# A change to a kernel

A Trainium2 kernel in Tile. Each change is traced through the code before it is run; then its result is given, and at the end why.

## The inputs

From the reference program:

~~~python
D_MODEL = 1024
BATCH = 1
SEQ = 512
DEPTH = 1
CHUNK = 64
QUERY_BLOCK = 128
HEAD_DIM = 64
SB_HEADS = 8
RW_HEADS = 8
BRANCH_WIDTH = 512
N_BRANCHES = 2
DECAY_LORA = 64
ICLR_LORA = 64
GATE_LORA = 160
D_FF = 2816
CONV_WIDTH = 3
NORM_EPS = 1e-6
GN_EPS = 64e-5
SB_COLS = 3 * BRANCH_WIDTH
RW_COLS = 3 * BRANCH_WIDTH + DECAY_LORA + ICLR_LORA + GATE_LORA
GATE_COLS = N_BRANCHES * D_MODEL
IN_COLS = SB_COLS + RW_COLS + GATE_COLS
kernel_name = "stickbreak_rwkv7_gated_hybrid"
_drawn_inputs = setup_inputs
def setup_inputs(seed: int = 0) -> dict:
    key = jax.random.key(seed)
    ks = jax.random.split(key, 26)
    L = DEPTH
    def nrm(k, shape, scale):
        return scale * jax.random.normal(k, shape, jnp.float32)
    def gain(k, shape):
        return 1.0 + 0.02 * jax.random.normal(k, shape, jnp.float32)
    return {
        "x": jax.random.normal(ks[0], (BATCH, SEQ, D_MODEL), jnp.float32),
        "attn_norm_g": gain(ks[1], (L, D_MODEL)),
        "w_in": nrm(ks[2], (L, D_MODEL, IN_COLS), D_MODEL ** -0.5),
        "q_norm_g": gain(ks[3], (L, HEAD_DIM)),
        "k_norm_g": gain(ks[4], (L, HEAD_DIM)),
        "rwkv_shift_mu": jax.random.uniform(ks[5], (L, RW_COLS), jnp.float32),
        "decay_base": jax.random.uniform(ks[6], (L, BRANCH_WIDTH), jnp.float32, minval=-6.0, maxval=1.0),
        "decay_up": nrm(ks[7], (L, DECAY_LORA, BRANCH_WIDTH), 0.5 * DECAY_LORA ** -0.5),
        "iclr_base": jax.random.uniform(ks[8], (L, BRANCH_WIDTH), jnp.float32, minval=-1.0, maxval=1.0),
        "iclr_up": nrm(ks[9], (L, ICLR_LORA, BRANCH_WIDTH), 0.5 * ICLR_LORA ** -0.5),
        "out_gate_up": nrm(ks[10], (L, GATE_LORA, BRANCH_WIDTH), GATE_LORA ** -0.5),
        "key_k": 0.85 + 0.02 * jax.random.normal(ks[11], (L, BRANCH_WIDTH), jnp.float32),
        "key_a": gain(ks[12], (L, BRANCH_WIDTH)),
        "bonus_rk": nrm(ks[13], (L, RW_HEADS, HEAD_DIM), 0.1),
        "group_norm_w": gain(ks[14], (L, BRANCH_WIDTH)),
        "group_norm_b": nrm(ks[15], (L, BRANCH_WIDTH), 0.02),
        "branch_gate_b": nrm(ks[16], (L, N_BRANCHES, D_MODEL), 0.02),
        "w_branch": nrm(ks[17], (L, N_BRANCHES, BRANCH_WIDTH, D_MODEL), BRANCH_WIDTH ** -0.5),
        "w_out": nrm(ks[18], (L, D_MODEL, D_MODEL), D_MODEL ** -0.5),
        "ffn_norm_g": gain(ks[19], (L, D_MODEL)),
        "w_ffn_up": nrm(ks[20], (L, D_MODEL, 2 * D_FF), D_MODEL ** -0.5),
        "ffn_conv_w": nrm(ks[21], (L, CONV_WIDTH, 2 * D_FF), CONV_WIDTH ** -0.5),
        "ffn_conv_b": nrm(ks[22], (L, 2 * D_FF), 0.02),
        "w_ffn_down": nrm(ks[23], (L, D_FF, D_MODEL), D_FF ** -0.5),
    }
def setup_inputs(seed=0):
    import zlib
    import numpy as np
    out = dict(_drawn_inputs(seed))
    spreads = {}
    factors = {'attn_norm_g': 3.549,
     'q_norm_g': 200.0,
     'k_norm_g': 200.0,
     'decay_up': 7.688,
     'key_k': 200.0,
     'key_a': 8.0,
     'group_norm_w': 185.15,
     'group_norm_b': 191.933,
     'branch_gate_b': 8.0,
     'ffn_norm_g': 21.847,
     'ffn_conv_b': 22.493}
    for name, (base, spread) in spreads.items():
        noise = np.random.default_rng([zlib.crc32(name.encode()), seed]).standard_normal(out[name].shape)
        drawn = base * np.exp(spread * noise) if base else spread * noise
        out[name] = __import__('jax').numpy.asarray(drawn.astype(out[name].dtype))
    for name, factor in factors.items():
        out[name] = (out[name] * factor).astype(out[name].dtype)
    return out
~~~

## The kernel

This version passes the check below.

~~~python
import math
from contextlib import ExitStack
import concourse.bass as bass
import concourse.tile as tile
from concourse import mybir
from concourse._compat import with_exitstack
F32 = mybir.dt.float32
F32R = mybir.dt.float32r
BF16 = mybir.dt.bfloat16
AF = mybir.ActivationFunctionType
ALU = mybir.AluOpType
PSUM = bass.MemoryType.PSUM
DRAM = bass.MemoryType.DRAM
P = 128
D = 1024
T = 512
KT = D // P
BW = 512
DFF = 2816
NFF = DFF // P
SBC = 3 * BW
RWC = 3 * BW + 64 + 64 + 160
GOFF = SBC + RWC
CH = 64
NC = T // CH
GAM = math.exp(-0.5)
NORM_EPS = 1e-6
GN_EPS = 64e-5
NEG = -1.0e30
_SPEC = [("ag", 8), ("fg", 8), ("mu", 15), ("db", 4), ("ib", 4), ("keyk", 4), ("keya", 4), ("rk", 4),
         ("gw", 4), ("gb", 4), ("bg", 16), ("cw0", 44), ("cw1", 44), ("cw2", 44), ("cb", 44),
         ("qg", 1), ("kg", 1)]
VOFF = {}
_o = 0
for _n, _w in _SPEC:
    VOFF[_n] = _o
    _o += _w
NVEC = _o
_ORDER = mybir.DependencyInfo(mybir.DependencyClass.NoSync, mybir.DependencyReason.DATA)
SET_LE = "natural_log_exp_and_others"
SET_SG = "sigmoid_and_others"
SET_SI = "silu_and_others"
@with_exitstack
def hybrid_block(ctx: ExitStack, tc: tile.TileContext, xT, w_in, vecs, decay_up, iclr_up, out_gate_up,
                 w_branch, w_out, w_up, w_down, out):
    nc = tc.nc
    V, A, G, PE = nc.vector, nc.scalar, nc.gpsimd, nc.tensor
    state = {"load": None, "members": [], "funcs": ()}
    def load_set(name, funcs):
        ld = A.preload_act_table_set(name)
        for m in state["members"]:
            tc.add_manual_dep(ld.ins, m.name, _ORDER, reason="table set order")
        state["load"], state["members"], state["funcs"] = ld, [], funcs
    def act(o, i, func, **kw):
        ins = A.activation(o, i, func, **kw)
        if func in (AF.Exp, AF.Ln, AF.Sigmoid, AF.Tanh, AF.Silu):
            assert func in state["funcs"], func
            tc.add_manual_dep(ins.ins, state["load"].ins.name, _ORDER, reason="table set order")
            state["members"].append(ins.ins)
        return ins
    def f(ap):
        return ap.bitcast(F32)
    cpool = ctx.enter_context(tc.tile_pool(name="const", bufs=1))
    keep = ctx.enter_context(tc.tile_pool(name="keep", bufs=1))
    wpool = ctx.enter_context(tc.tile_pool(name="w", bufs=2))
    dram = ctx.enter_context(tc.tile_pool(name="dram", bufs=2, space=DRAM))
    psd = ctx.enter_context(tc.tile_pool(name="psd", bufs=2, space=PSUM))
    vec = cpool.tile([P, NVEC], F32, name="vec")
    A.dma_start(vec, vecs)
    ident = cpool.tile([P, P], F32, name="ident")
    ones = cpool.tile([P, P], F32, name="ones")
    bo = cpool.tile([P, P], F32, name="bo")
    cen = cpool.tile([P, P], F32, name="cen")
    id2 = cpool.tile([P, CH], F32, name="id2")
    maskq = cpool.tile([P, P], F32, name="maskq")
    ntri = cpool.tile([P, P], F32R, name="ntri")
    none_ = cpool.tile([P, P], F32R, name="none")
    idb = cpool.tile([P, P], BF16, name="idb")
    mskb = cpool.tile([P, P], BF16, name="mskb")
    rst = cpool.tile([P, T], F32, name="rst")
    eps_n = cpool.tile([P, 1], F32, name="eps_n")
    eps_g = cpool.tile([P, 1], F32, name="eps_g")
    tmpc = keep.tile([P, P], F32, tag="rs2", name="tmpc")
    V.memset(ones, 1.0)
    V.memset(eps_n, NORM_EPS)
    V.memset(eps_g, GN_EPS)
    G.memset(ident, 0.0)
    G.affine_select(out=ident, in_=ident, compare_op=ALU.not_equal, fill=1.0, base=0,
                    pattern=[[-1, P]], channel_multiplier=1)
    V.memset(bo, 0.0)
    V.memset(bo[0:64, 0:64], 1.0)
    V.memset(bo[64:128, 64:128], 1.0)
    V.scalar_tensor_tensor(cen, bo, -1.0 / 64.0, ident, op0=ALU.mult, op1=ALU.add)
    V.tensor_copy(id2[0:64], ident[0:64, 0:64])
    V.tensor_copy(id2[64:128], ident[64:128, 64:128])
    V.memset(maskq, 1.0)
    for half in range(2):
        rows = slice(64 * half, 64 * half + 64)
        G.affine_select(out=maskq[rows, 0:64], in_=maskq[rows, 0:64], compare_op=ALU.is_ge, fill=0.0,
                        base=0, pattern=[[1, 64]], channel_multiplier=-1)
        G.affine_select(out=maskq[rows, 64:128], in_=maskq[rows, 64:128], compare_op=ALU.is_gt, fill=0.0,
                        base=0, pattern=[[1, 64]], channel_multiplier=-1)
    V.memset(tmpc, -1.0)
    V.tensor_copy(none_, tmpc)
    G.affine_select(out=tmpc, in_=tmpc, compare_op=ALU.is_ge, fill=0.0, base=0,
                    pattern=[[-1, P]], channel_multiplier=1)
    V.tensor_copy(ntri, tmpc)
    V.tensor_copy(idb, ident)
    mz = keep.tile([P, P], F32, tag="rs2", name="mz")
    V.memset(mz, 0.0)
    G.affine_select(out=mz, in_=mz, compare_op=ALU.is_gt, fill=NEG, base=0,
                    pattern=[[1, P]], channel_multiplier=-1)
    V.tensor_copy(mskb, mz)
    V.memset(rst, 1.0)
    V.memset(rst.rearrange("p (c t) -> p c t", t=CH)[:, :, CH - 1 : CH], 0.0)
    def vcol(n, i=0, w=1):
        return vec[:, VOFF[n] + i : VOFF[n] + i + w]
    mu1 = cpool.tile([P, 15], F32, name="mu1")
    V.tensor_scalar(mu1, vcol("mu", 0, 15), -1.0, 1.0, op0=ALU.mult, op1=ALU.add)
    ndb = cpool.tile([P, 8], F32, name="ndb")
    V.tensor_scalar(ndb, vcol("db", 0, 8), -1.0, None, op0=ALU.mult)
    ka1 = cpool.tile([P, 4], F32, name="ka1")
    V.tensor_scalar(ka1, vcol("keya", 0, 4), -1.0, 1.0, op0=ALU.mult, op1=ALU.add)
    qg8 = cpool.tile([P, 1], F32, name="qg8")
    V.tensor_scalar(qg8, vcol("qg"), 0.125, None, op0=ALU.mult)
    lup = cpool.tile([P, BW], F32, name="lup")
    ogu0 = cpool.tile([P, BW], F32, name="ogu0")
    ogu1 = cpool.tile([32, BW], F32, name="ogu1")
    A.dma_start(lup[0:64], decay_up)
    A.dma_start(lup[64:128], iclr_up)
    A.dma_start(ogu0, out_gate_up[0:128])
    A.dma_start(ogu1, out_gate_up[128:160])
    def load_w(src, nk):
        raw = wpool.tile([P, KT, P], F32, tag="wraw", name="wraw")
        nc.sync.dma_start(raw[:, 0:nk], src.rearrange("(k p) c -> p k c", p=P))
        hi = wpool.tile([P, KT, P], F32R, tag="whi", name="whi")
        lo = wpool.tile([P, KT, P], F32R, tag="wlo", name="wlo")
        A.copy(hi[:, 0:nk], raw[:, 0:nk])
        V.tensor_tensor(lo[:, 0:nk], raw[:, 0:nk], f(hi[:, 0:nk]), op=ALU.subtract)
        return hi, lo
    def split(hi, lo, src):
        A.copy(hi, src)
        V.tensor_tensor(lo, src, f(hi), op=ALU.subtract)
    def mm3(ps, w, acts, first=True, last=True):
        hi, lo = w
        n = len(acts)
        for k, (ah, al) in enumerate(acts):
            PE.matmul(ps, hi[:, k, :], ah, start=(first and k == 0), stop=False)
            PE.matmul(ps, hi[:, k, :], al, start=False, stop=False)
            PE.matmul(ps, lo[:, k, :], ah, start=False, stop=(last and k == n - 1))
    def bank(pool=None, tag="pd"):
        return (pool or psd).tile([P, T], F32, tag=tag, name=tag)
    hhi = keep.tile([P, KT, T], F32R, tag="hhi", name="hhi")
    hlo = keep.tile([P, KT, T], F32R, tag="hlo", name="hlo")
    load_set(SET_LE, (AF.Exp, AF.Ln))
    def inv_rms_bcast(rs, tmp, tiles, pool):
        acc = pool.tile([P, T], F32, tag="ssa", name="ssa")
        for k, t_ in enumerate(tiles):
            if k == 0:
                act(acc, t_, AF.Square)
            else:
                sq = pool.tile([P, T], F32, tag="ssq", name="ssq", bufs=2)
                act(sq, t_, AF.Square)
                V.tensor_tensor(acc, acc, sq, op=ALU.add)
        ps = bank()
        PE.matmul(ps, ones, acc, start=True, stop=True)
        act(tmp, ps, AF.Ln, scale=1.0 / D, bias=eps_n)
        act(rs, tmp, AF.Exp, scale=-0.5)
    with tc.tile_pool(name="p0", bufs=1) as p0:
        xt = p0.tile([P, KT, T], F32, name="xt")
        for k in range(0, KT, 2):
            nc.sync.dma_start(xt[:, k : k + 2], xT[k * P : (k + 2) * P].rearrange("(k p) t -> p k t", p=P))
        rs = p0.tile([P, T], F32, name="rs")
        tmp0 = p0.tile([P, T], F32, name="tmp0")
        inv_rms_bcast(rs, tmp0, [xt[:, k] for k in range(KT)], p0)
        for k in range(KT):
            hr = p0.tile([P, T], F32, tag="hr", name="hr", bufs=3)
            V.scalar_tensor_tensor(hr, xt[:, k], vcol("ag", k), rs, op0=ALU.mult, op1=ALU.mult)
            split(hhi[:, k], hlo[:, k], hr)
    h_acts = [(hhi[:, k], hlo[:, k]) for k in range(KT)]
    def project(c0):
        w = load_w(w_in[:, c0 : c0 + P], KT)
        ps = bank()
        mm3(ps, w, h_acts)
        return ps
    def shift_evac(dst, ps, mi, n=P):
        act(dst[0:n], ps[0:n], AF.Identity, scale=mu1[0:n, mi : mi + 1])
        V.scalar_tensor_tensor(dst[0:n, 1:T], ps[0:n, 0 : T - 1], vcol("mu", mi)[0:n], dst[0:n, 1:T],
                               op0=ALU.mult, op1=ALU.add)
    wal = keep.tile([P, T], F32, tag="rs2", name="wal")
    gl0 = cpool.tile([P, T], F32, name="gl0")
    gl1 = cpool.tile([32, T], F32, name="gl1")
    load_set(SET_SG, (AF.Sigmoid, AF.Tanh))
    RW0 = SBC
    ps = project(RW0 + 3 * BW)
    shift_evac(wal, ps, 12)
    act(wal[0:64], wal[0:64], AF.Tanh)
    ps = project(RW0 + 3 * BW + 128)
    shift_evac(gl0, ps, 13)
    act(gl0, gl0, AF.Sigmoid)
    ps = project(RW0 + 3 * BW + 256)
    shift_evac(gl1, ps, 14, 32)
    act(gl1, gl1, AF.Sigmoid)
    load_set(SET_LE, (AF.Exp, AF.Ln))
    o_sb = [keep.tile([P, T], F32, tag=f"o{i}", name=f"o{i}") for i in range(4)]
    o_rw = [keep.tile([P, T], F32, tag=f"o{i + 4}", name=f"o{i + 4}") for i in range(4)]
    ph1 = ExitStack()
    atp = ph1.enter_context(tc.tile_pool(name="at", bufs=1))
    rwp = ph1.enter_context(tc.tile_pool(name="rw", bufs=1))
    psr = ph1.enter_context(tc.tile_pool(name="psr", bufs=3, space=PSUM))
    psz = ph1.enter_context(tc.tile_pool(name="psz", bufs=2, space=PSUM))
    pso = ph1.enter_context(tc.tile_pool(name="pso", bufs=1, space=PSUM))
    TT = rwp.tile([64, 16, 64], F32, name="TT")
    G.memset(TT[32:64, :, 0:32], 0.0)
    def tmp(i):
        return rwp.tile([P, T], F32, tag=f"t{i}", name=f"t{i}")
    def rw_prep(p):
        d = {}
        pk = project(RW0 + BW + p * P)
        k = tmp(0)
        shift_evac(k, pk, 4 + p)
        pr_ = project(RW0 + p * P)
        r = tmp(1)
        shift_evac(r, pr_, p)
        pv = project(RW0 + 2 * BW + p * P)
        ARV = rwp.tile([P, NC, 3, CH], F32, tag="ARV", name="ARV", bufs=2)
        BK = rwp.tile([P, NC, 2, CH], F32, tag="BK", name="BK", bufs=1)
        vv = ARV[:, :, 2, :]
        pvc = pv.rearrange("p (c t) -> p c t", t=CH)
        act(vv, pvc, AF.Identity, scale=mu1[:, 8 + p : 9 + p])
        mv = vcol("mu", 8 + p)
        V.scalar_tensor_tensor(vv[:, :, 1:CH], pvc[:, :, 0 : CH - 1], mv, vv[:, :, 1:CH],
                               op0=ALU.mult, op1=ALU.add)
        V.scalar_tensor_tensor(vv[:, 1:NC, 0:1], pvc[:, 0 : NC - 1, CH - 1 : CH], mv, vv[:, 1:NC, 0:1],
                               op0=ALU.mult, op1=ALU.add)
        sic = rwp.tile([P, 2, T], F32, tag="sic", name="sic")
        for j in range(2):
            pl = bank(psr, "pr")
            PE.matmul(pl, lup[64 * j : 64 * j + 64, p * P : (p + 1) * P], wal[64 * j : 64 * j + 64, :],
                      start=True, stop=True)
            act(sic[:, j], pl, AF.Exp, scale=-1.0, bias=ndb[:, 4 * j + p : 4 * j + p + 1])
        V.tensor_scalar(sic, sic, 1.0, None, op0=ALU.add)
        V.reciprocal(sic, sic)
        s, ic = sic[:, 0], sic[:, 1]
        c = tmp(2)
        V.tensor_tensor_scan(c[:, ::-1], rst[:, ::-1], s[:, ::-1], 0.0, op0=ALU.mult, op1=ALU.add)
        fx = tmp(3)
        V.tensor_tensor(fx, c, s, op=ALU.subtract)
        GC = rwp.tile([P, NC, 1], F32, tag="GC", name="GC", bufs=2)
        act(GC, c.rearrange("p (c t) -> p c t", t=CH)[:, :, 0:1], AF.Exp, scale=-GAM)
        e1 = c
        act(e1, c, AF.Exp, scale=GAM)
        e2 = tmp(4)
        act(e2, fx, AF.Exp, scale=GAM)
        e3 = fx
        act(e3, fx, AF.Exp, scale=-GAM)
        def c3(a):
            return a.rearrange("p (c t) -> p c t", t=CH)
        sq = tmp(5)
        act(sq, k, AF.Square, scale=vcol("keyk", p))
        pn = bank(psr, "pr")
        PE.matmul(pn, bo, sq, start=True, stop=True)
        V.tensor_scalar(sq, pn, 1.0e-24, None, op0=ALU.max)
        act(sq, sq, AF.Ln)
        act(sq, sq, AF.Exp, scale=-0.5)
        kk = tmp(6)
        V.scalar_tensor_tensor(kk, k, vcol("keyk", p), sq, op0=ALU.mult, op1=ALU.mult)
        V.scalar_tensor_tensor(ARV[:, :, 1, :], c3(kk), -1.0, c3(e1), op0=ALU.mult, op1=ALU.mult)
        V.tensor_tensor(ARV[:, :, 0, :], c3(r), c3(e2), op=ALU.mult)
        V.tensor_tensor(kk, kk, ic, op=ALU.mult)
        V.tensor_tensor(BK[:, :, 0, :], c3(kk), c3(e3), op=ALU.mult)
        V.tensor_scalar(ic, ic, vcol("keya", p), ka1[:, p : p + 1], op0=ALU.mult, op1=ALU.add)
        V.tensor_tensor(k, k, ic, op=ALU.mult)
        V.tensor_tensor(BK[:, :, 1, :], c3(k), c3(e3), op=ALU.mult)
        rkb = rwp.tile([P, T], F32, tag="rkb", name="rkb", bufs=2)
        V.scalar_tensor_tensor(rkb, r, vcol("rk", p), k, op0=ALU.mult, op1=ALU.mult)
        d.update(ARV=ARV, BK=BK, GC=GC, rkb=rkb)
        return d
    def rw_stage1(d):
        ARV, BK = d["ARV"], d["BK"]
        sc = dram.tile([2, 16, 32, 32], F32, tag="sc", name="sc")
        d["QA"] = []
        for hf in range(2):
            QA = rwp.tile([P, 4, 2, 256], F32, tag="QA", name="QA", bufs=4)
            d["QA"].append(QA)
            for c2 in range(2):
                pp = [bank(psr, "pr"), bank(psr, "pr")]
                for h in range(2):
                    hr = slice(64 * h, 64 * h + 64)
                    for j in range(2):
                        c = 4 * hf + 2 * c2 + j
                        PE.matmul(pp[h][:, j * P : (j + 1) * P], BK[hr, c].rearrange("p s t -> p (s t)"),
                                  ARV[hr, c, 0:2].rearrange("p s t -> p (s t)"), start=True, stop=True)
                    V.tensor_tensor(QA[:, 2 * c2 : 2 * c2 + 2, h, 64:192],
                                    pp[h][:, 0:256].rearrange("p (j n) -> p j n", j=2),
                                    maskq[:, None, :].broadcast_to([P, 2, P]), op=ALU.mult)
                for j in range(2):
                    c = 4 * hf + 2 * c2 + j
                    PE.transpose(pp[j][:, 256:384], BK[:, c].rearrange("p s t -> p (s t)"), ident)
                    PE.transpose(pp[j][:, 384:512], ARV[:, c, 1:3].rearrange("p s t -> p (s t)"), ident)
                    A.copy(QA[:, 2 * c2 + j].rearrange("p h (s n) -> p s h n", s=4)[:, 0:4:3],
                           pp[j][:, 256:512].rearrange("p (s h n) -> p s h n", s=2, h=2))
            for b in range(2):
                nc.sync.dma_start(
                    sc[b, hf * 8 : hf * 8 + 8].rearrange("q i t -> i q t"),
                    QA[32 * b : 32 * b + 32].rearrange("p c h n -> p (c h) n")[:, :, 128 + 32 * b : 160 + 32 * b])
        d["sc"] = sc
    def rw_solve(d):
        E = G
        N = rwp.tile([32, 32, 32], F32, tag="N", name="N")
        nc.sync.dma_start(N, d["sc"].rearrange("b q i t -> (b q) i t"))
        U = rwp.tile([32, 32, 32], F32, tag="U", name="U")
        tm = rwp.tile([32, 256], F32, tag="tm", name="tm")
        E.memset(U, 0.0)
        E.memset(U.rearrange("p i t -> p (i t)")[:, ::33], 1.0)
        for s in range(31):
            n = 31 - s
            tv = tm[:, : (s + 1) * n].rearrange("p (i t) -> p i t", i=s + 1)
            E.tensor_tensor(tv, U[:, 0 : s + 1, s : s + 1].broadcast_to([32, s + 1, n]),
                            N[:, s : s + 1, s + 1 :].broadcast_to([32, s + 1, n]), op=ALU.mult)
            E.tensor_tensor(U[:, 0 : s + 1, s + 1 :], U[:, 0 : s + 1, s + 1 :], tv, op=ALU.add)
        ut = rwp.tile([16, 32, 32], F32, tag="N", name="ut")
        V.tensor_copy(ut, U[0:16].rearrange("p i t -> p t i"))
        su = dram.tile([2, 16, 32, 32], F32, tag="su", name="su")
        st = dram.tile([16, 32, 32], F32, tag="st", name="st")
        nc.sync.dma_start(su.rearrange("b q i t -> (b q) i t"), U)
        nc.sync.dma_start(st, ut)
        d["su"], d["st"] = su, st
    def rw_stage2(d):
        for b in range(2):
            nc.sync.dma_start(TT[32 * b : 32 * b + 32, :, 32 * b : 32 * b + 32],
                              d["su"][b].rearrange("q i t -> i q t"))
        U1 = rwp.tile([64, 16, 32], F32, tag="U1", name="U1")
        nc.sync.dma_start(U1[0:32], d["st"].rearrange("q i t -> i q t"))
        d["U1"] = U1
        QAs, U1, ARV = d["QA"], d["U1"], d["ARV"]
        pa = bank(psr, "pr")
        for q in range(16):
            QA = QAs[q // 8]
            PE.matmul(pa[32:64, q * 32 : q * 32 + 32], QA[0:32, (q % 8) // 2, q % 2, 160:192], U1[0:32, q],
                      start=True, stop=True)
        a1 = U1
        V.tensor_copy(a1[32:64].rearrange("p q n -> p (q n)"), pa[32:64])
        pu = bank(psr, "pr")
        for q in range(16):
            PE.matmul(pu[0:32, q * 32 : q * 32 + 32], a1[32:64, q], TT[32:64, q, 32:64], start=True, stop=True)
        V.tensor_copy(TT[0:32, :, 32:64], pu[0:32].rearrange("p (q n) -> p q n", q=16))
        d["MY"] = []
        for hf in range(2):
            QA = QAs[hf]
            pl = bank(psr, "pr")
            for q in range(8):
                PE.matmul(pl[0:64, q * 64 : q * 64 + 64], QA[64:128, q // 2, q % 2, 128:192],
                          QA[64:128, q // 2, q % 2, 192:256], start=True, stop=True)
            A.copy(QA[0:64].rearrange("p c h n -> p (c h) n")[:, :, 128:192],
                   pl[0:64].rearrange("p (q n) -> p q n", q=8))
            for c2 in range(2):
                px = bank(psr, "pr")
                for q in range(4):
                    ci, h = 2 * c2 + q // 2, q % 2
                    PE.matmul(px[0:64, q * P : (q + 1) * P], TT[:, hf * 8 + c2 * 4 + q],
                              QA[0:64, ci, h, 128:256], start=True, stop=True)
                pxv = px[0:64].rearrange("p (q n) -> p q n", q=4)
                qv = QA[0:64].rearrange("p c h n -> p (c h) n")[:, c2 * 4 : c2 * 4 + 4]
                A.copy(qv[:, :, 192:256], pxv[:, :, 0:64])
                V.tensor_copy(qv[:, :, 128:192], pxv[:, :, 64:128])
            pm = bank(psr, "pr")
            for ci in range(4):
                for h in range(2):
                    PE.matmul(pm[64 * h : 64 * h + 64, ci * P : (ci + 1) * P], QA[0:64, ci, h, 128:192],
                              QA[0:64, ci, h, 0:128], start=True, stop=True)
            MY = rwp.tile([P, 4, P], F32, tag="MY", name="MY", bufs=2)
            pmv = pm.rearrange("p (c n) -> p c n", c=4)
            V.tensor_tensor(MY[:, :, 0:64], pmv[:, :, 0:64], id2[:, None, :].broadcast_to([P, 4, 64]), op=ALU.add)
            V.tensor_tensor(MY[:, :, 64:128], pmv[:, :, 64:128], ARV[:, hf * 4 : hf * 4 + 4, 0, :], op=ALU.add)
            d["MY"].append(MY)
    def rw_state(d):
        Y = rwp.tile([P, T], F32, tag="Y", name="Y", bufs=1)
        S = None
        for c in range(NC):
            QA, MY, ci = d["QA"][c // 4], d["MY"][c // 4], c % 4
            if c < NC - 1:
                pS = bank(psr, "pr")
                for h in range(2):
                    hr = slice(64 * h, 64 * h + 64)
                    PE.matmul(pS[hr, 0:64], QA[:, ci, h, 0:64], QA[:, ci, h, 192:256],
                              start=True, stop=(c == 0))
                    if c > 0:
                        PE.matmul(pS[hr, 0:64], MY[hr, ci, 0:64], S[hr], start=False, stop=True)
            py = bank(psr, "pr")
            for h in range(2):
                hr = slice(64 * h, 64 * h + 64)
                PE.matmul(py[hr, 0:64], QA[:, ci, h, 192:256], QA[:, ci, h, 64:128], start=True, stop=(c == 0))
                if c > 0:
                    PE.matmul(py[hr, 0:64], S[hr], MY[hr, ci, 64:128], start=False, stop=True)
            if c < NC - 1:
                Sn = rwp.tile([P, CH], F32, tag="S", name="S", bufs=2)
                V.tensor_scalar(Sn, pS[:, 0:64], d["GC"][:, c + 1], None, op0=ALU.mult)
            A.copy(Y[:, c * CH : (c + 1) * CH], py[:, 0:64])
            if c < NC - 1:
                S = Sn
        d["Y"] = Y
    def rw_norm(p, d):
        pd_ = bank(psr, "pr")
        PE.matmul(pd_, cen, d["Y"], start=True, stop=True)
        sq = tmp(5)
        act(sq, pd_, AF.Square)
        yn = tmp(6)
        V.tensor_scalar(yn, pd_, vcol("gw", p), None, op0=ALU.mult)
        pv = bank(psr, "pr")
        PE.matmul(pv, bo, sq, start=True, stop=True)
        act(sq, pv, AF.Ln, scale=1.0 / 64.0, bias=eps_g)
        act(sq, sq, AF.Exp, scale=-0.5)
        V.tensor_tensor(yn, yn, sq, op=ALU.mult)
        pb = bank(psr, "pr")
        PE.matmul(pb, bo, d["rkb"], start=True, stop=True)
        V.tensor_tensor(sq.rearrange("p (c t) -> p c t", t=CH), pb.rearrange("p (c t) -> p c t", t=CH),
                        d["ARV"][:, :, 2, :], op=ALU.mult)
        V.scalar_tensor_tensor(yn, yn, vcol("gb", p), sq, op0=ALU.add, op1=ALU.add)
        pg = bank(psr, "pr")
        PE.matmul(pg, ogu0[:, p * P : (p + 1) * P], gl0, start=True, stop=False)
        PE.matmul(pg, ogu1[:, p * P : (p + 1) * P], gl1, start=False, stop=True)
        V.tensor_tensor(o_rw[p], pg, yn, op=ALU.mult)
    def attention(p):
        qk = []
        for j, g in ((0, qg8), (1, vcol("kg"))):
            ps = project(j * BW + p * P)
            raw = atp.tile([P, T], F32, tag=f"raw{j}", name=f"raw{j}")
            A.copy(raw, ps)
            sq = atp.tile([P, T], F32, tag="sq", name="sq")
            act(sq, ps, AF.Square)
            pn = bank()
            PE.matmul(pn, bo, sq, start=True, stop=True)
            act(sq, pn, AF.Ln, scale=1.0 / 64.0, bias=eps_n)
            act(sq, sq, AF.Exp, scale=-0.5)
            V.scalar_tensor_tensor(raw, raw, g, sq, op0=ALU.mult, op1=ALU.mult)
            qk.append(raw)
        qh, kh = qk
        ps = project(2 * BW + p * P)
        vT = atp.tile([P, T], F32, tag="e", name="vT", bufs=2)
        A.copy(vT, ps)
        pt = bank()
        for b in range(4):
            PE.transpose(pt[:, b * P : (b + 1) * P], vT[:, b * P : (b + 1) * P], ident)
        vt = atp.tile([P, 4, P], F32, tag="vt", name="vt")
        A.copy(vt, pt.rearrange("p (b n) -> p b n", b=4))
        po = bank(pso, "po")
        for h in range(2):
            hr = slice(64 * h, 64 * h + 64)
            sph, spl = [None] * 4, [None] * 4
            for j in range(3, -1, -1):
                n = T - P * j
                z = bank(psz, "pz")
                PE.matmul(z[:, 0:n], kh[hr, j * P : (j + 1) * P], qh[hr, j * P : T], start=True, stop=True)
                PE.matmul(z[:, 0:P], idb, mskb, start=False, stop=True, skip_group_check=True)
                e = atp.tile([P, T], F32, tag="e", name="e", bufs=2)
                act(e[:, 0:n], z[:, 0:n], AF.Abs)
                act(e[:, 0:n], e[:, 0:n], AF.Exp, scale=-1.0)
                act(e[:, 0:n], e[:, 0:n], AF.Ln, bias=1.0)
                V.scalar_tensor_tensor(e[:, 0:n], z[:, 0:n], 0.0, e[:, 0:n], op0=ALU.max, op1=ALU.add)
                sph[j] = atp.tile([P, n], F32R, tag=f"sph{j}", name=f"sph{j}")
                spl[j] = atp.tile([P, n], F32R, tag=f"spl{j}", name=f"spl{j}")
                split(sph[j], spl[j], e[:, 0:n])
                for i in range(3, j, -1):
                    o = (i - j) * P
                    PE.matmul(z[:, o:n], none_, sph[i], start=False, stop=True,
                              skip_group_check=True)
                    PE.matmul(z[:, o:n], none_, spl[i], start=False, stop=True,
                              skip_group_check=True)
                PE.matmul(z[:, 0:n], ntri, sph[j], start=False, stop=True,
                              skip_group_check=True)
                PE.matmul(z[:, 0:n], ntri, spl[j], start=False, stop=True, skip_group_check=True)
                w = atp.tile([P, T], F32, tag="wt", name="wt", bufs=1)
                act(w[:, 0:n], z[:, 0:n], AF.Exp)
                PE.matmul(po[hr, j * P : T], vt[:, j, hr], w[:, 0:n], start=(j == 3), stop=(j == 0),
                          skip_group_check=True)
        A.copy(o_sb[p], po)
    ds_ = {}
    def front(p):
        rw_stage1(ds_[p])
        rw_solve(ds_[p])
    def back(p):
        rw_stage2(ds_[p])
        rw_state(ds_[p])
        rw_norm(p, ds_[p])
    ds_[0] = rw_prep(0)
    front(0)
    ds_[1] = rw_prep(1)
    attention(0)
    for p in range(1, 4):
        front(p)
        back(p - 1)
        if p < 3:
            ds_[p + 1] = rw_prep(p + 1)
        attention(p)
    back(3)
    ph1.close()
    load_set(SET_SG, (AF.Sigmoid, AF.Tanh))
    ph2 = ExitStack()
    p2 = ph2.enter_context(tc.tile_pool(name="p2", bufs=1, reuse_waits="tile"))
    oh = p2.tile([P, 8, T], F32R, name="oh")
    ol = p2.tile([P, 8, T], F32R, name="ol")
    for i, t_ in enumerate(o_sb + o_rw):
        split(oh[:, i], ol[:, i], t_)
    mh = p2.tile([P, KT, T], F32R, name="mh")
    ml = p2.tile([P, KT, T], F32R, name="ml")
    for c in range(KT):
        terms = []
        for b in range(2):
            w = load_w(w_in[:, GOFF + b * D + c * P : GOFF + b * D + (c + 1) * P], KT)
            pg = bank()
            mm3(pg, w, h_acts)
            g = p2.tile([P, T], F32, tag="g", name="g", bufs=5)
            act(g, pg, AF.Identity, bias=vcol("bg", b * KT + c))
            act(g, g, AF.Sigmoid)
            w = load_w(w_branch[b, :, c * P : (c + 1) * P], 4)
            pu = bank()
            mm3(pu, w, [(oh[:, 4 * b + k], ol[:, 4 * b + k]) for k in range(4)])
            V.tensor_tensor(g, pu, g, op=ALU.mult)
            terms.append(g)
        V.tensor_tensor(terms[0], terms[0], terms[1], op=ALU.add)
        split(mh[:, c], ml[:, c], terms[0])
    load_set(SET_LE, (AF.Exp, AF.Ln))
    m_acts = [(mh[:, k], ml[:, k]) for k in range(KT)]
    x2 = [keep.tile([P, T], F32, tag=f"o{i}", name=f"x2_{i}") for i in range(KT)]
    h2h = keep.tile([P, KT, T], F32R, tag="hhi", name="h2h")
    h2l = keep.tile([P, KT, T], F32R, tag="hlo", name="h2l")
    for c in range(KT):
        xr = p2.tile([P, T], F32, tag="xr", name="xr", bufs=2)
        nc.sync.dma_start(xr, xT[c * P : (c + 1) * P])
        w = load_w(w_out[:, c * P : (c + 1) * P], KT)
        ps = bank()
        mm3(ps, w, m_acts)
        V.tensor_tensor(x2[c], ps, xr, op=ALU.add)
        xg = p2.tile([P, T], F32, tag="xg", name="xg", bufs=2)
        act(xg, x2[c], AF.Identity, scale=vcol("fg", c))
        split(h2h[:, c], h2l[:, c], xg)
    rs2 = keep.tile([P, T], F32, tag="rs2", name="rs2")
    tmp2 = p2.tile([P, T], F32, name="tmp2")
    inv_rms_bcast(rs2, tmp2, x2, p2)
    h2_acts = [(h2h[:, k], h2l[:, k]) for k in range(KT)]
    ph2.close()
    load_set(SET_SI, (AF.Silu,))
    p3 = ctx.enter_context(tc.tile_pool(name="p3", bufs=2))
    dh = p3.tile([P, NFF, T], F32R, name="dh", bufs=1)
    dl = p3.tile([P, NFF, T], F32R, name="dl", bufs=1)
    for b in range(NFF):
        cv = []
        for j in range(2):
            blk = j * NFF + b
            w = load_w(w_up[:, blk * P : (blk + 1) * P], KT)
            ps = bank()
            mm3(ps, w, h2_acts)
            u = p3.tile([P, T], F32, tag="u", name="u")
            V.tensor_tensor(u, ps, rs2, op=ALU.mult)
            c_ = p3.tile([P, T], F32, tag=f"cv{j}", name=f"cv{j}")
            act(c_, u, AF.Identity, scale=vcol("cw2", blk), bias=vcol("cb", blk))
            V.scalar_tensor_tensor(c_[:, 1:T], u[:, 0 : T - 1], vcol("cw1", blk), c_[:, 1:T],
                                   op0=ALU.mult, op1=ALU.add)
            V.scalar_tensor_tensor(c_[:, 2:T], u[:, 0 : T - 2], vcol("cw0", blk), c_[:, 2:T],
                                   op0=ALU.mult, op1=ALU.add)
            cv.append(c_)
        act(cv[0], cv[0], AF.Silu)
        V.tensor_tensor(cv[0], cv[0], cv[1], op=ALU.mult)
        split(dh[:, b], dl[:, b], cv[0])
    for c in range(KT):
        ps = bank()
        for k0 in range(0, NFF, KT):
            nk = min(KT, NFF - k0)
            w = load_w(w_down[k0 * P : (k0 + nk) * P, c * P : (c + 1) * P], nk)
            mm3(ps, w, [(dh[:, k0 + k], dl[:, k0 + k]) for k in range(nk)], first=(k0 == 0), last=(k0 + nk == NFF))
        V.tensor_tensor(x2[c], ps, x2[c], op=ALU.add)
        nc.sync.dma_start(out[c * P : (c + 1) * P], x2[c])
def _layout(inp):
    import numpy as np
    def col(a, n):
        return np.ascontiguousarray(np.asarray(a).reshape(n, P).T)
    mu = np.asarray(inp["rwkv_shift_mu"])[0]
    mu_p = np.concatenate([mu, np.zeros(15 * P - mu.size, mu.dtype)])
    cw = np.asarray(inp["ffn_conv_w"])[0]
    g = lambda n: np.asarray(inp[n])[0]
    cols = {"ag": col(g("attn_norm_g"), 8), "fg": col(g("ffn_norm_g"), 8), "mu": col(mu_p, 15),
            "db": col(g("decay_base"), 4), "ib": col(g("iclr_base"), 4), "keyk": col(g("key_k"), 4),
            "keya": col(g("key_a"), 4), "rk": col(g("bonus_rk"), 4), "gw": col(g("group_norm_w"), 4),
            "gb": col(g("group_norm_b"), 4), "bg": col(g("branch_gate_b"), 16),
            "cw0": col(cw[0], 44), "cw1": col(cw[1], 44), "cw2": col(cw[2], 44), "cb": col(g("ffn_conv_b"), 44),
            "qg": np.tile(g("q_norm_g"), 2)[:, None], "kg": np.tile(g("k_norm_g"), 2)[:, None]}
    vecs = np.ascontiguousarray(np.concatenate([cols[n] for n, _ in _SPEC], axis=1))
    return {"xT": np.ascontiguousarray(np.asarray(inp["x"])[0].T), "w_in": g("w_in"), "vecs": vecs,
            "decay_up": g("decay_up"), "iclr_up": g("iclr_up"), "out_gate_up": g("out_gate_up"),
            "w_branch": g("w_branch"), "w_out": g("w_out"), "w_up": g("w_ffn_up"), "w_down": g("w_ffn_down")}
def kernel(**inputs):
    import numpy as np
    import concourse.bacc as bacc
    from concourse.bass_utils import run_bass_kernel_spmd
    nc = bacc.Bacc("TRN2", target_bir_lowering=False, num_devices=1)
    arrays, args = {}, {}
    for name, a in _layout(inputs).items():
        a = np.ascontiguousarray(a)
        arrays[f"in_{name}"] = a
        args[name] = nc.dram_tensor(f"in_{name}", a.shape, mybir.dt.from_np(a.dtype), kind="ExternalInput").ap()
    args["out"] = nc.dram_tensor("out_T", (D, T), F32, kind="ExternalOutput").ap()
    with tile.TileContext(nc) as tc:
        hybrid_block(tc, **args)
    r = run_bass_kernel_spmd(nc, [arrays], core_ids=[0])
    return np.ascontiguousarray(r.results[0]["out_T"].T)[None]
~~~

## The check

Each version is built for the chip and then run in the instruction-level simulator with its race detector on. The run must end, and the outputs must be finite and agree with the reference within bounds. A version can fail by a data race, a semaphore race, a deadlock, NaN or inf, wrong values, a read of memory that it has not written, or a refusal by the build. The simulator fills memory that was never written with NaN and refuses most reads of bytes that still belong to an earlier tile. Tile gives a tile its slot at its first write; tiles of one tag take their slots in the order in which the code first writes them, while other ready work may be reordered; a deadlock over slots is found when the kernel is built.

## Change 1, to the kernel above

~~~diff
--- before.py
+++ after.py
@@ -58,6 +58,7 @@
             tc.add_manual_dep(ins.ins, state["load"].ins.name, _ORDER, reason="table set order")
             state["members"].append(ins.ins)
         return ins
+    pin = tc.keep_in_program_order
     def f(ap):
         return ap.bitcast(F32)
     cpool = ctx.enter_context(tc.tile_pool(name="const", bufs=1))
@@ -319,26 +320,30 @@
             E.tensor_tensor(tv, U[:, 0 : s + 1, s : s + 1].broadcast_to([32, s + 1, n]),
                             N[:, s : s + 1, s + 1 :].broadcast_to([32, s + 1, n]), op=ALU.mult)
             E.tensor_tensor(U[:, 0 : s + 1, s + 1 :], U[:, 0 : s + 1, s + 1 :], tv, op=ALU.add)
+        d["U"] = U
+    def rw_tail(d):
+        U = d["U"]
         ut = rwp.tile([16, 32, 32], F32, tag="N", name="ut")
-        V.tensor_copy(ut, U[0:16].rearrange("p i t -> p t i"))
+        pin(V.tensor_copy(ut, U[0:16].rearrange("p i t -> p t i")))
         su = dram.tile([2, 16, 32, 32], F32, tag="su", name="su")
         st = dram.tile([16, 32, 32], F32, tag="st", name="st")
-        nc.sync.dma_start(su.rearrange("b q i t -> (b q) i t"), U)
+        pin(nc.sync.dma_start(su.rearrange("b q i t -> (b q) i t"), U))
         nc.sync.dma_start(st, ut)
-        d["su"], d["st"] = su, st
-    def rw_stage2(d):
         for b in range(2):
             nc.sync.dma_start(TT[32 * b : 32 * b + 32, :, 32 * b : 32 * b + 32],
-                              d["su"][b].rearrange("q i t -> i q t"))
+                              su[b].rearrange("q i t -> i q t"))
         U1 = rwp.tile([64, 16, 32], F32, tag="U1", name="U1")
-        nc.sync.dma_start(U1[0:32], d["st"].rearrange("q i t -> i q t"))
+        nc.sync.dma_start(U1[0:32], st.rearrange("q i t -> i q t"))
         d["U1"] = U1
+    def rw_stage2(d):
         QAs, U1, ARV = d["QA"], d["U1"], d["ARV"]
         pa = bank(psr, "pr")
         for q in range(16):
             QA = QAs[q // 8]
-            PE.matmul(pa[32:64, q * 32 : q * 32 + 32], QA[0:32, (q % 8) // 2, q % 2, 160:192], U1[0:32, q],
-                      start=True, stop=True)
+            mm = PE.matmul(pa[32:64, q * 32 : q * 32 + 32], QA[0:32, (q % 8) // 2, q % 2, 160:192], U1[0:32, q],
+                           start=True, stop=True)
+            if q == 0:
+                pin(mm)
         a1 = U1
         V.tensor_copy(a1[32:64].rearrange("p q n -> p (q n)"), pa[32:64])
         pu = bank(psr, "pr")
@@ -488,11 +493,13 @@
     ds_[1] = rw_prep(1)
     attention(0)
     for p in range(1, 4):
+        rw_tail(ds_[p - 1])
         front(p)
         back(p - 1)
         if p < 3:
             ds_[p + 1] = rw_prep(p + 1)
         attention(p)
+    rw_tail(ds_[3])
     back(3)
     ph1.close()
     load_set(SET_SG, (AF.Sigmoid, AF.Tanh))
~~~

### Trace

Step 1, the hunks.
- Hunk 1 binds `pin = tc.keep_in_program_order`.
- Hunk 2 ends `rw_solve` at `d["U"] = U`. A new `rw_tail(d)` holds the `ut` copy (tag N), the DRAM tiles `su` and `st`, their stores, the two loads into `TT` and the load into `U1[0:32]`. The `ut` copy and the `su` store are pinned.
- The same hunk makes `rw_stage2` begin at `QAs, U1, ARV = ...` and pins its first `pa` matmul (q == 0).
- Hunk 3 calls `rw_tail(ds_[p - 1])` before `front(p)`, and `rw_tail(ds_[3])` before `back(3)`.

Step 2, names. Is every key written before it is read? `rw_tail` reads `d["U"]`, which `rw_solve` sets in `front(p)`. `rw_stage2` reads `d["U1"]`, which `rw_tail` sets.
- Calls: prep(0), front(0), prep(1), attention(0).
- p=1: tail(0), front(1), back(0), prep(2), attention(1).
- p=2: tail(1), front(2), back(1), prep(3), attention(2).
- p=3: tail(2), front(3), back(2), attention(3).
- After the loop: tail(3), back(3).

Each of the four heads-pairs gets one front, one tail and one back, in that order. The old keys `d["su"]` and `d["st"]` have no reader left in the printed code; the loads use the local `su` and `st`.

Step 3, tag N, one slot in `rwp`. First writes in code order are N(0) in front(0), ut(0) in tail(0), N(1) in front(1), ut(1) in tail(1), and so on to N(3), ut(3). Could ut(0) take the slot while N(0) is still read? N(0)'s last reader is the s = 30 multiply on GpSimd. The copy to `ut` reads U(0), whose last write follows that multiply, and the slot release depends on all accessors of N(0). Next, N(1) needs ut(0) released, and ut(0)'s only reader is `nc.sync.dma_start(st, ut)` in tail(0), which precedes front(1) in the code. The sequence of this tag is the same as before the change.

Step 4, tag U, one slot. U(0) now lives through prep(1) and attention(0). Is another U written in between? The only writer is `E.memset(U, 0.0)` in `rw_solve`, next reached in front(1), after tail(0). U(0)'s readers are the `ut` copy and the `su` store, both in tail(0), so U(1) waits on earlier code only. At the other end, tail(3) reads U(3), with no later U. Had tail(0) stood after front(1), the slot would have been held by a reader behind the next writer; the call order excludes that.

Step 5, `TT`, one persistent tile. Tail(0) loads `TT[0:32, :, 0:32]` and `TT[32:64, :, 32:64]` before front(1). Does front(1) touch `TT`? `rw_stage1` and `rw_solve` name QA, BK, ARV, sc, N, U and tm only. Back(0) reads `TT[32:64, q, 32:64]`, writes `TT[0:32, :, 32:64]`, then reads whole `TT[:, ...]` in the `px` matmuls. Tail(1) writes the diagonal blocks again after back(0) in program order, so its loads carry a write-after-read dependency on the `px` matmuls. A middle trip: back(1) sees tail(1)'s diagonal, not tail(2)'s, because tail(2) is called at p=3 after back(1). The lower-left zero block comes from `G.memset(TT[32:64, :, 0:32], 0.0)` and nothing overwrites it. The values are those of the matching pair throughout.

Step 6, tag U1, one slot. U1(0) is first written by the load in tail(0). Rows 0:32 are read by the `pa` matmuls; rows 32:64 are written by `V.tensor_copy(a1[32:64]...)` and then read by `pu`. U1(1) is first written in tail(1), after back(0). All readers of U1(0) precede it. The loaded 32 x 16 x 32 block matches `st.rearrange("q i t -> i q t")`, with both dim orders unchanged.

Step 7, the DRAM tiles. All readers of `su` and `st` are now in the same tail as their writers. The Trainium skill, under the DMA page, says a DMA that reads what an earlier one wrote must wait for its completion semaphore, since the same queue does not order them. Is that wait present? `su` and `st` are pool tiles, so the store and the load form a tracked read-after-write pair and a wait is generated. `pin` adds ordering and the printed lines remove no dependency. `sc` is untouched.

Step 8, the other rings under the new order. QA has four buffers: stage1(2) needs QA(0)'s two, last read in back(0)'s state loop, which is earlier code. ARV, GC and rkb have two: prep(2) follows back(0). BK has one: prep(2) follows front(1). MY has two: both halves of pair p are released by the end of back(p). The PSUM pools add to 2 + 3 + 2 + 1 = 8 banks, and no bank call is added. No new tile or larger shape appears, so no space sum is needed.

Step 9, the pins. Can forcing program order close a cycle?
- The pinned Vector copy waits for GpSimd's solve(p-1). Earlier Vector work (prep(p), attention(p-1)) does not depend on that copy, and solve(p-1) depends on N, loaded from `sc`, itself written by stage1(p-1). All of it is earlier code.
- The pinned `su` store on SP waits for the same solve. SP loads ahead of it are weights and the N load; loads behind it may be held, but nothing before it needs them.
- The pinned `pa` matmul on PE stands behind stage1(p)'s matmuls and transposes. It needs U1(p-1), `QA` of p-1 and a `pr` bank; the banks of stage1(p) are freed by its own mask multiplies and copies, also earlier code.

For every tag in steps 3 to 8, the plain program order acquires a slot only after releases by earlier instructions. A constraint towards program order thus cannot wait on something behind it. The table-load edges from `load_set` also point backwards.

Step 10, the form of the pin calls. `keep_in_program_order` is not defined in the printed lines, and the Trainium skill does not say what it takes. It is handed the instruction objects returned by `tensor_copy`, `dma_start` and `matmul`, and its return value is not used. `mm` exists for q == 0 before `pin(mm)`. This stays the one unseen item; nothing printed contradicts it.

Step 11, operand legality. The moved and pinned instructions keep their operands: a `[16, 32, 32]` SBUF copy on Vector, plain same-dtype DMAs on SP, and a matmul with both inputs on partitions 0:32 and its output on PSUM partitions 32:64. Nothing new meets an engine rule.

Step 12, weighing. No fault was followed to the end. The riskiest new access is the early overwrite of the shared `TT` by tail(p-1) ahead of front(p). It is closed by the call order `rw_tail(ds_[p - 1])` after the preceding trip's `back(p - 1)`, with the tracked write-after-read on `TT`. The remaining doubt is the builder's handling of the pins. The forecast is a pass.

Verdict before the run: it passes the check (chance of passing: 88 in 100).

### Result

The version passed the check.

## Why change 1 passed

A near version deadlocked:

~~~text
DeadlockException: Deadlock detected!
Tile U_1096 (needed by I-1098, InstMemset from kernel.py::315) is waiting for a slot of tag 'U' (without tag= or offset=, a tile's tag is its name) of pool 'rw' (bufs=1); all of that tag's slots are held by U_542.
Tile ut_1162 (needed by I-1163, InstTensorCopy from kernel.py::327) is waiting for a slot of tag 'N' of pool 'rw' (bufs=1); all of that tag's slots are held by N_1094.
Tile ARV_1492 (needed by I-1494, InstActivation from kernel.py::55) is waiting for a slot of tag 'ARV' (without tag= or offset=, a tile's tag is its name) of pool 'rw' (bufs=2); all of that tag's slots are held by ARV_435, ARV_707.
[cut]
~~~

From that version to this one:

~~~diff
--- before.py
+++ after.py
@@ -486,5 +486,4 @@
         rw_solve(ds_[p])
     def back(p):
-        rw_tail(ds_[p])
         rw_stage2(ds_[p])
         rw_state(ds_[p])
@@ -495,4 +494,5 @@
     attention(0)
     for p in range(1, 4):
+        rw_tail(ds_[p - 1])
         front(p)
         back(p - 1)
@@ -500,4 +500,5 @@
             ds_[p + 1] = rw_prep(p + 1)
         attention(p)
+    rw_tail(ds_[3])
     back(3)
     ph1.close()
~~~

The weak place is the order of first writes on the single-slot tags `U` and `N`. After the split, U of a pair stays live until `rw_tail` has made its `ut` copy and its `su` store. `rw_tail(ds_[p - 1])` stands before `front(p)`, so both reads precede the next `E.memset(U, 0.0)`, and `ut` takes the N slot before the next N does.

The near version called `rw_tail` inside `back(p)`, so `front(1)` came before the tail of pair 0. Its message names both halves of the cycle. U_1096 waits for U_542, whose remaining readers are in that tail. The first of them writes ut_1162, which waits for N_1094. N_1094 already holds the N slot and cannot be released, because its solve needs U_1096. ARV_1492 is most likely a consequence: the third pair's prep waits for ARV_435 and ARV_707, still needed by the blocked stages.

The rule comes from the task's statement of slots and is borne out by the message: tiles of one tag are first written in code order, so a tile's last reader must not depend, through a later tile of a full tag, on the tile that waits for its slot. The early loads into `TT` are kept right by `back(p - 1)` of the trip before. The simulator pass settles nothing about the chip.

The trace in hindsight. The forecast was right. Step 4, with step 3's order for tag N, decided it: step 4 even describes the near version, "Had tail(0) stood after front(1)". It gives only the U half; the message shows the N half too.

Three lists are false but harmless. Step 4, "The only writer is `E.memset(U, 0.0)`": the strided memset and the 31 adds also write U, and the solve also reads it. Step 5, "QA, BK, ARV, sc, N, U and tm only": `rw_stage1` also uses `pp`, `maskq` and `ident`. Step 9, "SP loads ahead of it are weights and the N load": the `xt` loads and, from the second trip on, the earlier tails' loads into `TT` and `U1` also stand ahead, as do the stores to `sc`; all are earlier code.

Step 12 ranks `TT` as riskiest; the U and N order was the one that broke nearby. The doubt of step 10 about `keep_in_program_order` rested on an unseen definition; the pass settles that the builder accepts these calls.

To carry over. When a solve and its hand-off are split into separately called functions, list for each single-slot tag the first writes in call order, and check that no tile's last reader depends, through a later tile of a full tag, on the tile that waits for its slot.
